# A change to a kernel

A Trainium2 kernel in Tile for eight cores. Each change is traced through the code before it is run; then its result is given, and at the end why.

## The inputs

From the reference program:

~~~python
D_MODEL = 2048
BATCH = 1
SEQ = 128
DEPTH = 2
DEC_BATCH = 1
DEC_SEQ = 512
PAST_LEN = 128
GRID_W = 64
N_HEADS = 16
N_KV_HEADS = 4
HEAD_DIM = 128
GROUP = N_HEADS // N_KV_HEADS
BRANCH = N_HEADS * HEAD_DIM
KV_W = N_KV_HEADS * HEAD_DIM
PROJ_W = 2 * BRANCH + 2 * KV_W
N_MIXERS = 2
N_WINDOW_LAYERS = (DEPTH + 1) // 2
WINDOW = 128
Q_BLOCK = 128
ROPE_THETA = 10000.0
EPS = 1e-6
NEG_INF = -1e30
kernel_name = "hybrid_dit_prefix_window_axial_gqa_step"
_drawn_inputs = setup_float32
def setup_float32(seed: int = 0) -> dict:
    key = jax.random.key(0)
    ks = jax.random.split(key, 14)
    f32 = jnp.float32
    cache_shape = (DEC_BATCH, DEPTH, PAST_LEN, N_KV_HEADS, HEAD_DIM)
    return {
        "x_prompt": jax.random.normal(ks[0], (BATCH, SEQ, D_MODEL), f32),
        "x_sample": jax.random.normal(ks[1], (DEC_BATCH, DEC_SEQ, D_MODEL), f32),
        "c": jax.random.normal(ks[2], (DEC_BATCH, D_MODEL), f32),
        "cache_k": jax.random.normal(ks[3], cache_shape, f32),
        "cache_v": jax.random.normal(ks[4], cache_shape, f32),
        "c_ctx": jax.random.normal(ks[5], (D_MODEL,), f32),
        "norm_g": 1.0 + 0.02 * jax.random.normal(ks[6], (DEPTH, D_MODEL), f32),
        "w_mod": 0.5 * D_MODEL ** -0.5 * jax.random.normal(ks[7], (DEPTH, D_MODEL, 3 * D_MODEL), f32),
        "b_mod": 0.02 * jax.random.normal(ks[8], (DEPTH, 3 * D_MODEL), f32),
        "w_in": D_MODEL ** -0.5 * jax.random.normal(ks[9], (DEPTH, D_MODEL, PROJ_W), f32),
        "q_norm_g": 1.0 + 0.02 * jax.random.normal(ks[10], (DEPTH, HEAD_DIM), f32),
        "k_norm_g": 1.0 + 0.02 * jax.random.normal(ks[11], (DEPTH, HEAD_DIM), f32),
        "sinks": jax.random.normal(ks[12], (N_WINDOW_LAYERS, N_HEADS), f32),
        "w_out": BRANCH ** -0.5 * jax.random.normal(ks[13], (DEPTH, BRANCH, D_MODEL), f32),
    }
def setup_float32(seed=0):
    import zlib
    import numpy as np
    out = dict(_drawn_inputs(seed))
    spreads = {}
    factors = {'cache_k': 5.351,
     'cache_v': 4.281,
     'norm_g': 2.9,
     'q_norm_g': 8.0,
     'k_norm_g': 2.82,
     'sinks': 8.0}
    for name, (base, spread) in spreads.items():
        noise = np.random.default_rng([zlib.crc32(name.encode()), seed]).standard_normal(out[name].shape)
        drawn = base * np.exp(spread * noise) if base else spread * noise
        out[name] = __import__('jax').numpy.asarray(drawn.astype(out[name].dtype))
    for name, factor in factors.items():
        out[name] = (out[name] * factor).astype(out[name].dtype)
    return out
def setup_inputs():
    return {k: jnp.asarray(v).astype(jnp.bfloat16) for k, v in setup_float32(0).items()}
~~~

## The kernel

This version passes the check below. Lines that stand in the diff are not repeated here, as marked.

~~~python
import math
import numpy as np
import ml_dtypes
from concourse import mybir
import concourse.bass as bass
AF = mybir.ActivationFunctionType
ALU = mybir.AluOpType
AX = mybir.AxisListType
BF = mybir.dt.bfloat16
F32 = mybir.dt.float32
HF = mybir.dt.float16
P = 128
NC8 = 8
KT = 16
NCH = 5
EPS = 1e-6
NEG = -1e30
def input_shard_spec():
    r8 = ("core_a", "core_b", "hbm")
    r4 = ("core_a", "core_b")
    return {
        "x_prompt": (None, None, r8),
        "x_sample": (None, None, r8),
        "norm_g": (None, r8),
        "sinks": (None, r8),
        "cache_k": (None, None, None, r4, None),
        "cache_v": (None, None, None, r4, None),
        "w_out": (None, None, r8),
    }
def _consts():
    row = np.repeat(np.arange(8), 64).astype(np.float32)
    col = np.tile(np.arange(64), 8).astype(np.float32)
    inv = (np.float32(10000.0) ** (-np.arange(32, dtype=np.float32) / np.float32(32))).astype(np.float32)
    ang = np.stack([row[:, None] * inv, col[:, None] * inv], axis=1)
    cos, sin = np.cos(ang), np.sin(ang)
    t = np.stack([cos, sin, -sin], axis=0)
    t = t.reshape(3, 4, P, 64).transpose(2, 0, 1, 3).reshape(P, 3 * 4 * 64)
    i = np.arange(P)
    ident = np.eye(P, dtype=np.float32)
    prev = np.where(i[None, :] >= i[:, None], 0.0, NEG)
    nxt = np.where(i[None, :] <= i[:, None], 0.0, NEG)
    m = np.concatenate([ident, prev, nxt], axis=1)
    return np.ascontiguousarray(t.astype(np.float32)), np.ascontiguousarray(m.astype(ml_dtypes.bfloat16))
def kernel(tc, ins, outs):
    nc = tc.nc
    pid = nc.sync.partition_id()
    cs_np, m_np = _consts()
    cs_d = nc.inline_tensor(cs_np, name="rope_tab")
    m_d = nc.inline_tensor(m_np, name="mask_tab")
    def after(ins_, *deps):
        for d in deps:
            tc.add_manual_dep(
                ins_.ins, d.ins.name,
                mybir.DependencyInfo(mybir.DependencyClass.Sync, mybir.DependencyReason.DATA),
                reason="load pacing",
            )
    with (
        tc.sbuf_pool(name="const", bufs=1) as cp,
        tc.sbuf_pool(name="wt", bufs=1) as wp,
        tc.sbuf_pool(name="xch", bufs=1) as xp,
        tc.sbuf_pool(name="act", bufs=1) as ap_,
        tc.sbuf_pool(name="wk", bufs=2) as wk,
        tc.psum_pool(name="ps", bufs=1) as pp,
    ):
        h_all = [xp.tile([P, NC8, 2 * P], HF, name=f"hT_{c}") for c in range(NCH)]
        y_all = [xp.tile([P, NC8, 2 * P], HF, name=f"yT_{c}") for c in range(NCH)]
        hT = [h_all, h_all]
        yT = [y_all, y_all]
        ssq0_all = xp.tile([NC8, NCH * P], F32, name="ssq0_all")
        ssq1_all = [xp.tile([NC8, P], F32, name=f"ssq1_all{c}") for c in range(NCH)]
# ... lines 71 to 83 stand in the diff
            rows = cp.tile([48, P], BF, name="rows")
            nc.sync.dma_start(out=rows[0:16, :], in_=ins["c"][0].rearrange("(k p) -> k p", p=P))
            nc.sync.dma_start(out=rows[16:32, :], in_=ins["c_ctx"].rearrange("(k p) -> k p", p=P))
            nc.sync.dma_start(out=rows[32:36, :], in_=ins["norm_g"].rearrange("l (h p) -> (l h) p", p=P))
            for l in range(2):
                nc.sync.dma_start(
                    out=rows[36 + 6 * l : 42 + 6 * l, :],
                    in_=ins["b_mod"][l].rearrange("(w r) -> w r", w=3)[:, bass.ds(pid * 256, 256)].rearrange(
# ... lines 92 to 117 stand in the diff
                ds = []
                if "z" in what and l not in wz:
                    wz[l] = wp.tile([P, KT, 256], BF, name="wz")
                if "q" in what:
                    ds.append(nc.sync.dma_start(out=wq[l][:, r, 0:256], in_=src[:, r, bass.ds(pid * 256, 256)]))
                if "k" in what:
                    ds.append(nc.sync.dma_start(out=wq[l][:, r, 256:384], in_=src[:, r, bass.ds((pid // 2) * 128 + 4096, 128)]))
                    ds.append(nc.sync.dma_start(out=wq[l][:, r, 384:512], in_=src[:, r, bass.ds((pid // 2) * 128 + 4608, 128)]))
                if "z" in what:
                    ds.append(nc.sync.dma_start(out=wz[l][:, r, :], in_=src[:, r, bass.ds(pid * 256 + 2048, 256)]))
                for d in ds:
                    after(d, *deps)
            def load_wo(l, deps=()):
                src = ins["w_out"][l].rearrange("(k p) c -> p k c", p=P)
                wo[l] = wp.tile([P, KT, 256], BF, name="wo")
# ... lines 133 to 139 stand in the diff
            kctx = cp.tile([P, 2, P], BF, name="kctx")
            vctx = cp.tile([P, 2, P], BF, name="vctx")
            for k in range(0, KT, 4):
                load_win(0, k, 4, what="qk")
            nc.sync.dma_start(out=cst[:], in_=cs_d[:, :].rearrange("p (a b c) -> p a b c", a=3, b=4))
            for l in range(2):
                nc.sync.dma_start(out=gb[l][:, 0, :], in_=ins["q_norm_g"][l : l + 1, :].broadcast_to([P, P]))
                nc.sync.dma_start(out=gb[l][:, 1, :], in_=ins["k_norm_g"][l : l + 1, :].broadcast_to([P, P]))
            nc.sync.dma_start(out=snk[:], in_=ins["sinks"][0:1, :].broadcast_to([P, 2]))
# ... lines 149 to 156 stand in the diff
            nc.vector.memset(eps2[:, 1:2], 128.0 * EPS)
            nc.vector.memset(eps2[:, 2:3], 1.0)
            idh = cp.tile([P, P], HF, name="idh")
            nc.vector.tensor_copy(idh[:], ident)
            ones_b = cp.tile([P, P], BF, name="ones_b")
            nc.vector.memset(ones_b[:], 1.0)
            ones_f = cp.tile([NC8, P], F32, name="ones_f")
            nc.vector.memset(ones_f[:], 1.0)
            def ps(tag="pj", dt=HF):
                if tag == "pj":
                    return pp.tile([P, 512], F32, name="pj", bufs=2)
                if tag == "S":
                    return pp.tile([P, 1024], F32, name="S", bufs=2)
                if tag == "pt":
                    return pp.tile([P, 1024], dt, name="pt", bufs=1)
                if tag == "o":
                    return pp.tile([P, 512], F32, name="o", bufs=1)
            pt = ps("pt", BF)
            nc.tensor.transpose(pt[:, 0:48], rows[:], ident[0:48, 0:48])
            vec = cp.tile([P, 48], F32, name="vec")
            nc.vector.tensor_copy(vec[:], pt[:, 0:48])
            th_c = cp.tile([P, 32], F32, name="th_c")
            nc.vector.tensor_scalar(th_c[:], vec[:, 0:32], -80.0, None, op0=ALU.max)
            nc.scalar.activation(th_c[:], th_c[:], AF.Exp, scale=-1.0)
            nc.scalar.activation(th_c[:], th_c[:], AF.Ln, bias=eps2[:, 2:3])
            nc.scalar.activation(th_c[:], th_c[:], AF.Exp, scale=-1.0)
            sc = cp.tile([P, KT, 2], HF, name="sc")
            nc.vector.tensor_tensor(
                sc[:].rearrange("p k s -> p s k"), th_c[:].rearrange("p (s k) -> p s k", s=2),
                vec[:, 0:32].rearrange("p (s k) -> p s k", s=2), op=ALU.mult
            )
            x0T = ap_.tile([P, 2, NCH * P], BF, name="x0T")
            for g in range(0, 10, 5):
                pt = ps("pt", BF)
                for j in range(5):
                    nc.tensor.transpose(pt[:, j * P : (j + 1) * P], xtok[:, j, (g // 5) * P : (g // 5 + 1) * P], ident)
                nc.vector.tensor_copy(x0T[:, g // 5, :], pt[:, 0 : 5 * P])
            sq0 = ap_.tile([P, 2, NCH * P], BF, name="sq0")
            for h in range(2):
                nc.scalar.activation(sq0[:, h, :], x0T[:, h, :], AF.Square)
            row0 = cp.tile([1, NCH * P], F32, name="row0")
            for a, b in ((0, 512), (512, 640)):
                pr = ps()
                for h in range(2):
                    nc.tensor.matmul(pr[0:1, 0 : b - a], ones_b[:, 0:1], sq0[:, h, a:b], start=h == 0, stop=h == 1)
                nc.vector.tensor_copy(row0[:, a:b], pr[0:1, 0 : b - a])
            bcast(ssq0_all[:], row0[:], "R p f -> S (R p) f")
            modv = {}
            def mod_gemv(l, whichs):
                pm = ps("o")
                for i, (w, h) in enumerate([(w, h) for w in whichs for h in range(2)]):
                    src = wm[l, 2] if w == 2 else wm[l, 0]
                    off = (0 if w == 2 else w * 256) + h * P
                    for k in range(KT):
                        nc.tensor.matmul(
                            pm[:, 2 * i : 2 * i + 2], src[:, k, off : off + P], sc[:, k, :], start=k == 0, stop=k == KT - 1
                        )
                n = 2 * len(whichs)
                m = cp.tile([P, n, 2], F32, name=f"mod{l}_{whichs[0]}")
                b0 = 36 + 6 * l + 2 * whichs[0]
                nc.vector.tensor_tensor(
                    m[:], pm[:, 0 : 2 * n].rearrange("p (i s) -> p i s", s=2),
                    vec[:, b0 : b0 + n].unsqueeze(2).broadcast_to([P, n, 2]), op=ALU.add,
                )
                return m
            def mod_ss(l):
                m = mod_gemv(l, (0, 1))
                a = cp.tile([P, 2, 2], F32, name=f"a{l}")
                for h in range(2):
                    gv = vec[:, 32 + 2 * l + h : 33 + 2 * l + h]
                    nc.vector.tensor_scalar(a[:, h, :], m[:, 2 + h, :], 1.0, gv, op0=ALU.add, op1=ALU.mult)
                nc.vector.tensor_scalar(a[:], a[:], math.sqrt(2048.0), None, op0=ALU.mult)
                modv[l] = (a, m)
            def mod_gate(l):
                m = mod_gemv(l, (2,))
                return m
            def rs_from(pss, n, name):
                rs = wk.tile([P, n], F32, name=name, bufs=2 if n == P else 1)
                nc.scalar.activation(rs[:], pss, AF.Ln, bias=eps2[:, 0:1])
                nc.scalar.activation(rs[:], rs[:], AF.Exp, scale=-0.5)
                return rs
            def h_own(l, c, xT, rs):
                a, m = modv[l]
                s = 1 if c == 0 else 0
                ho = wk.tile([P, 2, P], HF, name="ho", bufs=3)
                for h in range(2):
                    t = wk.tile([P, P], F32, name="ho_t", bufs=2)
                    nc.vector.scalar_tensor_tensor(t[:], xT[:, h, :], a[:, h, s : s + 1], rs, op0=ALU.mult, op1=ALU.mult)
                    nc.vector.tensor_scalar(ho[:, h, :], t[:], m[:, h, s : s + 1], None, op0=ALU.add)
                bcast(hT[l][c][:], ho[:].rearrange("p a b -> p (a b)"), "R p f -> S p R f")
            mod_ss(0)
            rsb0 = []
            for a, b in ((0, 512), (512, 640)):
                pr = ps()
                nc.tensor.matmul(pr[:, 0 : b - a], ones_f[:], ssq0_all[:, a:b], start=True, stop=True)
                rsb0.append(rs_from(pr[:, 0 : b - a], b - a, "rs1" if a else "rs0"))
            for c in range(NCH):
                rs = rsb0[0][:, c * P : (c + 1) * P] if c < 4 else rsb0[1][:, 0:P]
                h_own(0, c, x0T[:, :, c * P : (c + 1) * P], rs)
            def tables(l):
                g3 = cp.tile([P, 3, P], F32, name=f"g3_{l}")
                for i in range(2):
                    nc.gpsimd.tensor_copy(g3[:, i, :], gb[l][:, 0, :])
                nc.gpsimd.tensor_scalar(g3[:, 2, :], gb[l][:, 1, :], math.sqrt(128.0), None, op0=ALU.mult)
                ta = cp.tile([P, 4, 3, P], F32, name="ta")
                tb = cp.tile([P, 4, 3, P], F32, name="tb")
                gv = g3[:].rearrange("p h (a x f) -> p h a x f", a=2, x=2)
                for blk in range(4):
                    tav = ta[:, blk].rearrange("p h (a x f) -> p h a x f", a=2, x=2)
                    tbv = tb[:, blk].rearrange("p h (a x f) -> p h a x f", a=2, x=2)
                    for x in range(2):
                        for dst, which, gx in ((tav, 0, x), (tbv, 2 if x == 0 else 1, 1 - x)):
                            cv = cst[:, which, blk, :].rearrange("p (a f) -> p a f", a=2).unsqueeze(1).broadcast_to([P, 3, 2, 32])
                            nc.gpsimd.tensor_tensor(dst[:, :, :, x, :], cv, gv[:, :, :, gx, :], op=ALU.mult)
                return g3, ta, tb
            nsink = cp.tile([P, 2], F32, name="nsink")
            sinkf = cp.tile([P, 2], F32, name="sinkf")
            nc.vector.tensor_copy(sinkf[:], snk[:])
            nc.vector.tensor_scalar(nsink[:], snk[:], -1.0, None, op0=ALU.mult)
            def layer_attn_in(l):
                g3, ta, tb = tables(l)
                st = {}
                st["kT"] = ap_.tile([P, 6, P], HF, name="kT")
                st["v"] = ap_.tile([P, 5, P], HF, name="v")
                st["qT"] = [ap_.tile([P, 2, P], HF, name=f"qT{c}") for c in range(NCH)]
                st["sz"] = [ap_.tile([P, 2, P], BF, name=f"sz{c}") for c in range(NCH)]
                st["r3"] = [ap_.tile([P, 4], F32, name=f"r3_{c}") for c in range(NCH)]
                st["nr"] = [ap_.tile([P, 2], F32, name=f"nr_{c}") for c in range(NCH)]
                kT, v = st["kT"], st["v"]
                pt = ps("pt", BF)
                nc.tensor.transpose(pt[:, 0:P], kctx[:, l, :], ident)
                nc.vector.tensor_copy(kT[:, 5, :], pt[:, 0:P])
# ... lines 289 to 294 stand in the diff
                            start=k == 0, stop=k == KT - 1,
                        )
                    r3 = st["r3"][c]
                    ss = wk.tile([P, 4], F32, name="ss", bufs=2)
                    junk = wk.tile([P, P], BF, name="junk", bufs=2)
                    for i in range(3):
# ... lines 301 to 309 stand in the diff
                        )
                        nc.vector.scalar_tensor_tensor(
                            qk[:, 2, :], pj[:, 256:384], r3[:, 2:3], g3[:, 2, :], op0=ALU.mult, op1=ALU.mult
                        )
# ... lines 314 to 325 stand in the diff
                        m2 = wk.tile([P, 3, P], F32, name="m2", bufs=2)
                        nc.vector.tensor_tensor(
                            m1[:], pj[:, 0:384].rearrange("p (h d) -> p h d", h=3), ta[:, b], op=ALU.mult
                        )
                        pv = pj[:, 0:384].rearrange("p (h x f) -> p h x f", h=6, x=2)
                        tv = tb[:, b].rearrange("p h (a x f) -> p (h a) x f", a=2, x=2)
# ... lines 332 to 340 stand in the diff
                    nc.vector.tensor_copy(st["qT"][c][:].rearrange("p h t -> p (h t)"), pt[:, 0:256])
                    nc.vector.tensor_copy(kT[:, c, :], pt[:, 256:384])
                def zproj(c):
                    pj = ps()
                    for h in range(2):
                        for k in range(KT):
                            last["z", c] = nc.tensor.matmul(
                                pj[:, h * P : (h + 1) * P], wz[l][:, k, h * P : (h + 1) * P],
                                hT[l][c][:, k // 2, (k % 2) * P : (k % 2 + 1) * P],
                                start=k == 0, stop=k == KT - 1,
                            )
                    th = wk.tile([P, 2, 256], F32, name="th", bufs=1)
                    nc.vector.tensor_scalar(th[:, 0, :], pj[:, 0:256], -80.0, None, op0=ALU.max)
# ... lines 354 to 419 stand in the diff
                        nc.tensor.matmul(
                            o[:, 0:256], vv, PT[:, j].rearrange("p h q -> p (h q)"), start=j == 0, stop=j == len(slots) - 1
                        )
# ... lines 423 to 454 stand in the diff
                cs = slice(c * P, (c + 1) * P)
                for o in range(2):
                    nc.vector.scalar_tensor_tensor(
                        x1T[:, o, cs], pj[:, o * P : (o + 1) * P], gate0[:, o, s : s + 1], x0T[:, o, cs], op0=ALU.mult, op1=ALU.add
# ... lines 459 to 485 stand in the diff
                for h in range(2):
                    dg = wk.tile([P, P], HF, name="dg", bufs=2)
                    nc.vector.tensor_scalar(dg[:], ident, gate1[:, h, s : s + 1], None, op0=ALU.mult)
                    nc.tensor.matmul(pg[:, h * P : (h + 1) * P], ones_b[:], dg[:], start=True, stop=True)
                gt = cp.tile([P, 256], F32, name=f"gateb{s}")
                nc.vector.tensor_copy(gt[:], pg[:, 0:256])
                gateb.append(gt)
            x1tok = ap_.tile([P, NCH, 256], HF, name="xtok")
            for c in range(NCH):
                pt = ps("pt")
# ... lines 496 to 505 stand in the diff
                    nc.tensor.matmul(
                        pj[:, 0:256], yT[1][c][:, k // 2, (k % 2) * P : (k % 2 + 1) * P], wo[1][:, k, :],
                        start=k == 0, stop=k == KT - 1,
                    )
                t = wk.tile([P, 256], F32, name="ot", bufs=2)
                nc.vector.tensor_tensor(t[:], pj[:, 0:256], gateb[s][:], op=ALU.mult)
                oo = wk.tile([P, 256], BF, name="oo", bufs=2)
                nc.vector.tensor_tensor(oo[:], t[:], x1tok[:, c, :], op=ALU.add)
# ... lines 514 to 516 stand in the diff
~~~

## The check

Each version is built for the chip and then run in the instruction-level simulator with its race detector on. The run must end, and the outputs must be finite and agree with the reference within bounds. A version can fail by a data race, a semaphore race, a deadlock, NaN or inf, wrong values, a read of memory that it has not written, or a refusal by the build. The simulator fills memory that was never written with NaN and refuses most reads of bytes that still belong to an earlier tile. Tile gives a tile its slot at its first write; tiles of one tag take their slots in the order in which the code first writes them, while other ready work may be reordered; a deadlock over slots is found when the kernel is built.

## Change 1, to the kernel above

~~~diff
--- before.py
+++ after.py
@@ -71,13 +71,19 @@
         kv_all = [xp.tile([P, NC8, 2 * P], BF, name=f"kv_all{l}") for l in range(2)]
         shared = [t[:] for t in h_all + y_all + ssq1_all + kv_all] + [ssq0_all[:]]
         nsem = 1 + 2 * NCH + 2 * NCH + NCH + 2 + NCH
-        with tc.collective(replica_groups=[list(range(8))], shared_outs=shared, sems=nsem) as cc:
+        with (
+            tc.collective(replica_groups=[list(range(8))], shared_outs=shared, sems=nsem) as cc,
+            tc.manual_schedule(engines={mybir.EngineType.PE}),
+        ):
             sem_i = [0]
             def bcast(dst, src, pattern):
                 s = cc.sems[sem_i[0]]
                 sem_i[0] += 1
                 inc = cc.remote_dma_broadcast_einops(dst, src, remote_sem=s, repeat=pattern)
                 cc.wait_inc(s, inc, acquire=[dst])
+            xtok = ap_.tile([P, NCH, 256], BF, name="xtok")
+            nc.sync.dma_start(out=xtok[:, 0, :], in_=ins["x_prompt"][0])
+            nc.sync.dma_start(out=xtok[:, 1:5, :], in_=ins["x_sample"][0].rearrange("(b p) c -> p b c", p=P))
             msk = cp.tile([P, 3 * P], BF, name="msk")
             ident, mprev, mnext = msk[:, 0:P], msk[:, P : 2 * P], msk[:, 2 * P : 3 * P]
             nc.sync.dma_start(out=msk[:], in_=m_d[:, :])
@@ -92,26 +98,27 @@
                         "w (h p) -> w h p", p=P
                     ),
                 )
-            xtok = ap_.tile([P, NCH, 256], BF, name="xtok")
-            nc.sync.dma_start(out=xtok[:, 0, :], in_=ins["x_prompt"][0])
-            nc.sync.dma_start(out=xtok[:, 1:5, :], in_=ins["x_sample"][0].rearrange("(b p) c -> p b c", p=P))
             wm = {}
             wq = [wp.tile([P, KT, 512], BF, name=f"wq{l}") for l in range(2)]
             wz, wo = {}, {}
-            def load_mod(l, whichs, deps=()):
+            def load_mod(l, whichs, deps=(), step=8, depth=0):
+                hist = []
                 src = ins["w_mod"][l].rearrange("(k p) c -> p k c", p=P)
                 if 2 in whichs:
                     wm[l, 2] = wp.tile([P, KT, 256], BF, name="wm_g")
                 else:
                     wm[l, 0] = wp.tile([P, KT, 512], BF, name="wm_s")
                 for w in whichs:
-                    for k in range(0, KT, 8):
+                    for k in range(0, KT, step):
                         if w == 2:
-                            dst = wm[l, 2][:, k : k + 8, :]
+                            dst = wm[l, 2][:, k : k + step, :]
                         else:
-                            dst = wm[l, 0][:, k : k + 8, w * 256 : (w + 1) * 256]
-                        d = nc.sync.dma_start(out=dst, in_=src[:, k : k + 8, bass.ds(pid * 256 + w * 2048, 256)])
+                            dst = wm[l, 0][:, k : k + step, w * 256 : (w + 1) * 256]
+                        d = nc.sync.dma_start(out=dst, in_=src[:, k : k + step, bass.ds(pid * 256 + w * 2048, 256)])
                         after(d, *deps)
+                        if depth and len(hist) >= depth:
+                            after(d, hist[-depth])
+                        hist.append(d)
             def load_win(l, k, n, deps=(), what="qkvz"):
                 src = ins["w_in"][l].rearrange("(k p) c -> p k c", p=P)
                 r = slice(k, k + n)
@@ -133,7 +140,9 @@
                 for k in range(0, KT, 8):
                     d = nc.sync.dma_start(out=wo[l][:, k : k + 8, :], in_=src[:, k : k + 8, :])
                     after(d, *deps)
-            load_mod(0, (0, 1))
+            load_mod(0, (0, 1), step=4, depth=3)
+            for k in range(0, KT, 8):
+                load_win(0, k, 8, what="z")
             cst = cp.tile([P, 3, 4, 64], F32, name="cst")
             gb = [cp.tile([P, 2, P], BF, name=f"gb{l}") for l in range(2)]
             snk = cp.tile([P, 2], BF, name="snk")
@@ -149,8 +158,6 @@
             for l in range(2):
                 nc.sync.dma_start(out=kctx[:, l, :], in_=ins["cache_k"][0, l, :, 0, :])
                 nc.sync.dma_start(out=vctx[:, l, :], in_=ins["cache_v"][0, l, :, 0, :])
-            for k in range(0, KT, 8):
-                load_win(0, k, 8, what="z")
             nc.scalar.preload_act_table_set("natural_log_exp_and_others")
             eps2 = cp.tile([P, 3], F32, name="eps2")
             nc.vector.memset(eps2[:, 0:1], 2048.0 * EPS)
@@ -289,6 +296,7 @@
                 last = {}
                 def qkv(c):
                     pj = ps()
+                    st["pj", c] = pj
                     for k in range(KT):
                         last["qkv", c] = nc.tensor.matmul(
                             pj[:], hT[l][c][:, k // 2, (k % 2) * P : (k % 2 + 1) * P], wq[l][:, k, :],
@@ -301,9 +309,9 @@
                         nc.scalar.activation(junk[:], pj[:, i * P : (i + 1) * P], AF.Square, accum_out=ss[:, i : i + 1])
                     nc.scalar.activation(ss[:, 0:3], ss[:, 0:3], AF.Ln, bias=eps2[:, 1:2])
                     nc.scalar.activation(r3[:, 0:3], ss[:, 0:3], AF.Exp, scale=-0.5)
-                    nc.vector.tensor_scalar(st["nr"][c][:], r3[:, 0:2], -1.0, None, op0=ALU.mult)
                     nc.scalar.activation(v[:, c, :], pj[:, 384:512], AF.Copy)
-                    qk = wk.tile([P, 3, P], HF, name="qk", bufs=2)
+                    qk = wk.tile([P, 3, P], HF, name="qk", bufs=3)
+                    st["qk", c] = qk
                     if c == 0:
                         nc.vector.tensor_tensor(
                             qk[:, 0:2, :], pj[:, 0:256].rearrange("p (h d) -> p h d", h=2), g3[:, 0:2, :], op=ALU.mult
@@ -314,12 +322,7 @@
                         kvo = wk.tile([P, 2, P], BF, name="kvo", bufs=1)
                         nc.gpsimd.tensor_copy(kvo[:, 0, :], qk[:, 2, :])
                         nc.gpsimd.tensor_copy(kvo[:, 1, :], v[:, c, :])
-                        bcast(kv_all[l][:], kvo[:].rearrange("p a b -> p (a b)"), "R p f -> S p R f")
-                        for i in range(2):
-                            nc.sync.dma_start(
-                                out=outs[2 + i][0, l],
-                                in_=kv_all[l][:].rearrange("p (j two) f -> p j two f", two=2)[:, :, 0, i * P : (i + 1) * P],
-                            )
+                        st["kvo"] = kvo
                     else:
                         b = c - 1
                         m1 = wk.tile([P, 3, P], F32, name="m1", bufs=2)
@@ -332,9 +335,19 @@
                         mv = m2[:].rearrange("p h (a x f) -> p (h a) x f", a=2, x=2)
                         for x in range(2):
                             nc.vector.tensor_tensor(mv[:, :, x, :], pv[:, :, 1 - x, :], tv[:, :, x, :], op=ALU.mult)
-                        nc.vector.tensor_tensor(qk[:, 0:2, :], m1[:, 0:2, :], m2[:, 0:2, :], op=ALU.add)
                         nc.vector.tensor_tensor(m1[:, 2, :], m1[:, 2, :], m2[:, 2, :], op=ALU.add)
                         nc.scalar.activation(qk[:, 2, :], m1[:, 2, :], AF.Copy, scale=r3[:, 2:3])
+                        nc.vector.tensor_tensor(qk[:, 0:2, :], m1[:, 0:2, :], m2[:, 0:2, :], op=ALU.add)
+                    nc.vector.tensor_scalar(st["nr"][c][:], r3[:, 0:2], -1.0, None, op0=ALU.mult)
+                def kvout():
+                    bcast(kv_all[l][:], st["kvo"][:].rearrange("p a b -> p (a b)"), "R p f -> S p R f")
+                    for i in range(2):
+                        nc.sync.dma_start(
+                            out=outs[2 + i][0, l],
+                            in_=kv_all[l][:].rearrange("p (j two) f -> p j two f", two=2)[:, :, 0, i * P : (i + 1) * P],
+                        )
+                def tr(c):
+                    qk = st["qk", c]
                     pt = ps("pt")
                     for i in range(3):
                         nc.tensor.transpose(pt[:, i * P : (i + 1) * P], qk[:, i, :], idh[:])
@@ -354,66 +367,77 @@
                     nc.scalar.activation(th[:, 1, :], th[:, 0, :], AF.Exp, scale=-1.0)
                     nc.scalar.activation(th[:, 1, :], th[:, 1, :], AF.Ln, bias=eps2[:, 2:3])
                     nc.scalar.activation(th[:, 1, :], th[:, 1, :], AF.Exp, scale=-1.0)
-                    nc.vector.tensor_tensor(
+                    nc.gpsimd.tensor_tensor(
                         st["sz"][c][:].rearrange("p h t -> p (h t)"), th[:, 1, :], th[:, 0, :], op=ALU.mult
                     )
-                def attn(c):
+                def keys(c):
                     if c == 0:
-                        slots, masks = [0], {}
-                    elif l == 0:
+                        return [0], {}
+                    if l == 0:
                         lo, hi = max(1, c - 1), min(4, c + 1)
-                        slots = list(range(lo, hi + 1)) + [5]
                         masks = {}
                         if c - 1 >= 1:
                             masks[c - 1] = mprev
                         if c + 1 <= 4:
                             masks[c + 1] = mnext
+                        return list(range(lo, hi + 1)) + [5], masks
+                    return [1, 2, 3, 4, 5], {}
+                def smax(c, h):
+                    slots, masks = keys(c)
+                    n = len(slots) * P
+                    S = ps("S")
+                    q = st["qT"][c][:, h, :]
+                    j = 0
+                    while j < len(slots):
+                        s0 = slots[j]
+                        if s0 in masks:
+                            nc.tensor.matmul(S[:, j * P : (j + 1) * P], q, kT[:, s0, :], start=True, stop=False)
+                            nc.tensor.matmul(S[:, j * P : (j + 1) * P], ident, masks[s0], start=False, stop=True)
+                            j += 1
+                            continue
+                        e = j
+                        while e < len(slots) and slots[e] == s0 + (e - j) and slots[e] not in masks and (e // 4) == (j // 4):
+                            e += 1
+                        nc.tensor.matmul(
+                            S[:, j * P : e * P], q, kT[:, s0 : s0 + e - j, :].rearrange("p a b -> p (a b)"),
+                            start=True, stop=True,
+                        )
+                        j = e
+                    rm = wk.tile([P, 4], F32, name="rm", bufs=6)
+                    nc.vector.reduce_max(rm[:, 0:1], S[:, 0:n], axis=AX.X)
+                    if l == 0:
+                        nc.vector.tensor_scalar(
+                            rm[:, 1:2], rm[:, 0:1], st["nr"][c][:, h : h + 1], nsink[:, h : h + 1], op0=ALU.mult, op1=ALU.min
+                        )
                     else:
-                        slots, masks = [1, 2, 3, 4, 5], {}
+                        nc.vector.tensor_scalar(rm[:, 1:2], rm[:, 0:1], st["nr"][c][:, h : h + 1], None, op0=ALU.mult)
+                    Pm = wk.tile([P, 5 * P], HF, name="Pm", bufs=4)
+                    nc.scalar.activation(
+                        Pm[:, 0:n], S[:, 0:n], AF.Exp, bias=rm[:, 1:2], scale=st["r3"][c][:, h : h + 1], accum_out=rm[:, 2:3]
+                    )
+                    if l == 0:
+                        nc.scalar.activation(rm[:, 3:4], sinkf[:, h : h + 1], AF.Exp, bias=rm[:, 1:2])
+                        nc.gpsimd.tensor_tensor(rm[:, 2:3], rm[:, 2:3], rm[:, 3:4], op=ALU.add)
+                    nc.vector.reciprocal(rm[:, 3:4], rm[:, 2:3])
+                    nc.gpsimd.tensor_scalar(Pm[:, 0:n], Pm[:, 0:n], rm[:, 3:4], None, op0=ALU.mult)
+                    st["Pm", c, h] = Pm
+                def ptr(c, h):
+                    slots, _ = keys(c)
                     n = len(slots) * P
-                    PT = wk.tile([P, 5, 2, P], HF, name="PT", bufs=2)
-                    for h in range(2):
-                        S = ps("S")
-                        q = st["qT"][c][:, h, :]
-                        j = 0
-                        while j < len(slots):
-                            s0 = slots[j]
-                            if s0 in masks:
-                                nc.tensor.matmul(S[:, j * P : (j + 1) * P], q, kT[:, s0, :], start=True, stop=False)
-                                nc.tensor.matmul(S[:, j * P : (j + 1) * P], ident, masks[s0], start=False, stop=True)
-                                j += 1
-                                continue
-                            e = j
-                            while e < len(slots) and slots[e] == s0 + (e - j) and slots[e] not in masks and (e // 4) == (j // 4):
-                                e += 1
-                            nc.tensor.matmul(
-                                S[:, j * P : e * P], q, kT[:, s0 : s0 + e - j, :].rearrange("p a b -> p (a b)"),
-                                start=True, stop=True,
-                            )
-                            j = e
-                        rm = wk.tile([P, 4], F32, name="rm", bufs=4)
-                        nc.vector.reduce_max(rm[:, 0:1], S[:, 0:n], axis=AX.X)
-                        if l == 0:
-                            nc.vector.tensor_scalar(
-                                rm[:, 1:2], rm[:, 0:1], st["nr"][c][:, h : h + 1], nsink[:, h : h + 1], op0=ALU.mult, op1=ALU.min
-                            )
-                        else:
-                            nc.vector.tensor_scalar(rm[:, 1:2], rm[:, 0:1], st["nr"][c][:, h : h + 1], None, op0=ALU.mult)
-                        Pm = wk.tile([P, 5 * P], HF, name="Pm", bufs=3)
-                        nc.scalar.activation(
-                            Pm[:, 0:n], S[:, 0:n], AF.Exp, bias=rm[:, 1:2], scale=st["r3"][c][:, h : h + 1], accum_out=rm[:, 2:3]
-                        )
-                        if l == 0:
-                            nc.scalar.activation(rm[:, 3:4], sinkf[:, h : h + 1], AF.Exp, bias=rm[:, 1:2])
-                            nc.vector.tensor_tensor(rm[:, 2:3], rm[:, 2:3], rm[:, 3:4], op=ALU.add)
-                        nc.vector.reciprocal(rm[:, 3:4], rm[:, 2:3])
-                        nc.vector.tensor_scalar(Pm[:, 0:n], Pm[:, 0:n], rm[:, 3:4], None, op0=ALU.mult)
-                        pt = ps("pt")
-                        for j in range(len(slots)):
-                            nc.tensor.transpose(pt[:, j * P : (j + 1) * P], Pm[:, j * P : (j + 1) * P], idh[:])
-                        nc.vector.tensor_copy(
-                            PT[:, 0 : len(slots), h, :], pt[:, 0:n].rearrange("p (j q) -> p j q", q=P)
-                        )
+                    if h == 0:
+                        st["PT", c] = wk.tile([P, 5, 2, P], HF, name="PT", bufs=2)
+                    PT, Pm = st["PT", c], st["Pm", c, h]
+                    pt = ps("pt")
+                    for j in range(len(slots)):
+                        nc.tensor.transpose(pt[:, j * P : (j + 1) * P], Pm[:, j * P : (j + 1) * P], idh[:])
+                    src = pt[:, 0:n].rearrange("p (j q) -> p j q", q=P)
+                    if h == 0:
+                        nc.vector.tensor_copy(PT[:, 0 : len(slots), h, :], src)
+                    else:
+                        nc.scalar.activation(PT[:, 0 : len(slots), h, :], src, AF.Copy)
+                def pv(c):
+                    slots, _ = keys(c)
+                    PT = st["PT", c]
                     o = ps("o")
                     for j, s0 in enumerate(slots):
                         vv = vctx[:, l, :] if s0 == 5 else v[:, s0, :]
@@ -423,32 +447,35 @@
                     yo = wk.tile([P, 256], HF, name="yo", bufs=3)
                     nc.vector.tensor_tensor(yo[:], o[:, 0:256], st["sz"][c][:].rearrange("p h t -> p (h t)"), op=ALU.mult)
                     bcast(yT[l][c][:], yo[:], "R p f -> S p R f")
-                return qkv, zproj, attn, last
-            qkv, zproj, attn, last = layer_attn_in(0)
-            for c in range(NCH):
-                qkv(c)
-            d0 = last["qkv", 0]
-            load_mod(0, (2,), deps=[d0])
-            load_wo(0, deps=[last["qkv", 1]])
-            zproj(0)
-            attn(0)
-            load_mod(1, (0, 1), deps=[last["qkv", 3]])
-            for c in range(1, NCH):
-                zproj(c)
-                attn(c)
+                def run(text):
+                    for tok in text.split():
+                        f, a = tok[0], [int(x) for x in tok[1:]]
+                        {"Q": qkv, "T": tr, "Z": zproj, "S": smax, "X": ptr, "V": pv}[f](*a)
+                return run, kvout, last
+            run, kvout, last = layer_attn_in(0)
+            run("Z0 Z1 Z2 Z3 Z4 Q0 Q1 T0 S00 S01")
+            load_mod(0, (2,), deps=[last["z", 4]])
+            load_wo(0, deps=[last["z", 4]])
+            load_mod(1, (0, 1), deps=[last["qkv", 0]])
+            run("Q2 T1 X00 X01 V0")
+            kvout()
+            run("Q3 T2 S10 S11")
+            for k in range(0, KT, 4):
+                load_win(1, k, 4, what="z" if k == 99 else "qk", deps=[last["qkv", 2 if k < 8 else 3]])
+            run("Q4 T3 X10 S20 X11 V1 S21")
             gate0 = mod_gate(0)
-            for k in range(0, KT, 4):
-                load_win(1, k, 4, what="qk", deps=[last["z", 1 if k < 8 else 2]])
+            run("T4 X20 S30 X21 V2 S31")
             mod_ss(1)
+            run("X30 S40 X31 V3 S41")
             x1T = ap_.tile([P, 2, NCH * P], F32, name="x1T")
             x1b = ap_.tile([P, 2, NCH * P], HF, name="sq0")
-            lastO = None
-            for c in range(NCH):
+            o0 = {}
+            def O0(c):
                 s = 1 if c == 0 else 0
                 pj = ps()
                 for o in range(2):
                     for k in range(KT):
-                        lastO = nc.tensor.matmul(
+                        o0["last", c] = nc.tensor.matmul(
                             pj[:, o * P : (o + 1) * P], wo[0][:, k, o * P : (o + 1) * P],
                             yT[0][c][:, k // 2, (k % 2) * P : (k % 2 + 1) * P], start=k == 0, stop=k == KT - 1,
                         )
@@ -459,27 +486,49 @@
                     )
                 sq = wk.tile([P, 2, P], BF, name="sq1", bufs=2)
                 nc.scalar.activation(sq[:], x1T[:, :, cs], AF.Square)
-                nc.scalar.activation(x1b[:, :, cs], x1T[:, :, cs], AF.Copy)
+                nc.gpsimd.tensor_copy(x1b[:, :, cs], x1T[:, :, cs])
+                o0["sq", c] = sq
+            def R0(c):
                 pr = ps("o")
+                sq = o0["sq", c]
                 for o in range(2):
                     nc.tensor.matmul(pr[0:1, 0:P], ones_b[:, 0:1], sq[:, o, :], start=o == 0, stop=o == 1)
                 row = wk.tile([1, P], F32, name="row1", bufs=2)
                 nc.vector.tensor_copy(row[:], pr[0:1, 0:P])
                 bcast(ssq1_all[c][:], row[:], "R p f -> S (R p) f")
+            def B0(c):
                 pr2 = ps("o")
                 nc.tensor.matmul(pr2[:, 0:P], ones_f[:], ssq1_all[c][:], start=True, stop=True)
                 rs = rs_from(pr2[:, 0:P], P, "rs1")
-                h_own(1, c, x1T[:, :, cs], rs[:])
-                if c == 0:
-                    for k in range(0, KT, 8):
-                        load_win(1, k, 8, what="z", deps=[lastO])
-                if c == 1:
-                    load_mod(1, (2,), deps=[lastO])
+                h_own(1, c, x1T[:, :, c * P : (c + 1) * P], rs[:])
+            O0(0)
+            run("X40")
+            O0(1)
+            R0(0)
+            run("X41 V4")
+            O0(2)
+            R0(1)
+            B0(0)
+            for k in range(0, KT, 8):
+                load_win(1, k, 8, what="z", deps=[last["z", 4]])
+            load_mod(1, (2,), deps=[o0["last", 0]])
+            O0(3)
+            R0(2)
+            B0(1)
+            O0(4)
+            R0(3)
+            B0(2)
             load_wo(1)
-            qkv, zproj, attn, last = layer_attn_in(1)
-            for c in range(NCH):
-                qkv(c)
+            run, kvout, last = layer_attn_in(1)
+            run("Q0")
+            R0(4)
+            B0(3)
+            run("Q1 T0")
+            B0(4)
+            run("Q2 T1 S00 S01 Z0 Q3 T2 X00 X01 V0")
+            kvout()
             gate1 = mod_gate(1)
+            run("Q4 T3 Z1 T4 S10")
             gateb = []
             for s in range(2):
                 pg = ps("o")
@@ -496,10 +545,7 @@
                 for h in range(2):
                     nc.tensor.transpose(pt[:, h * P : (h + 1) * P], x1b[:, h, c * P : (c + 1) * P], idh[:])
                 nc.vector.tensor_copy(x1tok[:, c, :], pt[:, 0:256])
-            for c in range(NCH):
-                zproj(c)
-                attn(c)
-            for c in range(NCH):
+            def O1(c):
                 s = 1 if c == 0 else 0
                 pj = ps()
                 for k in range(KT):
@@ -514,3 +560,11 @@
                 bcast(h_all[c][:].bitcast(BF), oo[:], "R p f -> S p R f")
                 dst = outs[0][0] if c == 0 else outs[1][0, (c - 1) * P : c * P, :]
                 nc.sync.dma_start(out=dst, in_=h_all[c][:].bitcast(BF).rearrange("p r f -> p (r f)"))
+            run("S11 Z2 X10 S20 X11 V1 S21 Z3 X20 S30 X21 V2 S31 Z4 X30 S40 X31 V3 S41")
+            O1(0)
+            run("X40")
+            O1(1)
+            run("X41 V4")
+            O1(2)
+            O1(3)
+            O1(4)
~~~

### Trace

1. Hunks in order.
 - `tc.manual_schedule` for PE is opened: tensor instructions now run in written order.
 - `xtok` and its two loads move to the front.
 - `load_mod` gains `step`, `depth` and `hist`.
 - The layer 0 `wz` load moves ahead of the small tables.
 - `qkv` stores `pj`, `qk`, `kvo`; `qk` goes to 3 bufs; `nr` is written later; the kv broadcast moves into `kvout`, the transposes into `tr`.
 - The `sz` multiply moves to GpSimd.
 - `attn` splits into `smax`, `ptr`, `pv`; `rm` goes to 6 bufs, `Pm` to 4; the `rm` add and `Pm` scaling move to GpSimd, and half of the PT copies to ScalarE.
 - A `run` string orders the stages; load deps change.
 - Layer 0 output splits into `O0`, `R0`, `B0`; the `x1b` copy moves to GpSimd.
 - Layer 1 and `O1` are interleaved the same way.

2. PSUM: `pj` 2 banks, `S` 2×2, `pt` one (1024 two-byte elements), `o` one. Eight in all, unchanged. No tag is added.

3. SBUF grows by 768 (`qk`) + 1280 (`Pm`) + 64 (`rm`, padded). In bytes per partition:
 - wp: 32768 + 8192 + 8192 + 16384 + 8192 = 73728.
 - xp: 20480 + 20480 + 2560 + 2560 + 8192 = 54272.
 - ap_: `xtok`, `x0T`, `sq0` 7680, `kT` 1536, `v` 1280, `qT` 2560, `sz` 2560, `r3` and `nr` 320, `x1T` 5120 = 21056.
 - cp: about 27840, of which `ta`/`tb` 12288, `cst` 3072, `g3` 3072, `row0` 2560, `gateb` 2048.
 - wk: `rs0` 2048, `rs1` 1024, `ho` 1536, `ho_t` 1024, `ss` 64, `junk` 512, `qk` 2304, `kvo` 512, `m1` and `m2` 6144, `th` 2048, `rm` 192, `Pm` 5120, `PT` 5120, `yo` 1536, `sq1` 1024, `row1` 1024, `dg` 512, `ot` 2048, `oo` 1024 = 34816.
 The total is 211712. The Trainium skill's SBUF page gives about 208 KiB usable. It fits with about 1,200 bytes to spare, unless the builder takes more of its own.

4. Can fixed PE order demand a tile before its data is produced later on PE? Layer 0: `Z0 Z1 Z2 Z3 Z4 Q0 Q1 T0 S00 S01`. `S00` needs `qT[0]` and `kT[0]`, both from `T0`. `S10` uses slots 1, 2, 5: `T1` and `T2` precede it, and slot 5 is filled in `layer_attn_in`. `S20` (slots 1, 2, 3, 5) follows `T3`; `S30` (2, 3, 4, 5) follows `T4`; `S40` comes later. Every `V` follows both of its `X` and has its `v` from an earlier `Q`. `V0` has `sz0` from `Z0`.

5. Layer 1: `Q0` needs `h` of chunk 0, from `B0(0)`, which is earlier. `Q1` and `Q2` follow `B0(1)` and `B0(2)`; `B0(3)` precedes `Q1`, `B0(4)` precedes `Q2`, so `Q3` and `Q4` are served. `S10` needs keys 1 to 5 and comes after `T4`. `Z1` precedes `V1`, and `Z2`, `Z3`, `Z4` precede their `V`. `O0(4)` follows `V4`; `O1(0)` follows `V0`.

6. Do slots run out along that order?
 - `qk`: Q0, Q1 live, T0 frees one before Q2; at most 2 of 3.
 - `Pm`: S10, S11, X10, S20, X11, S21; at most 2 of 4.
 - `PT`: X40, then X41 and V4; at most 1 or 2.
 - `sq1` (2 bufs): O0(0), O0(1), R0(0), O0(2), R0(1), O0(3), R0(2), O0(4), R0(3), R0(4). O0(2) comes after R0(0) frees the first slot, O0(4) after R0(2).
 - `pj`, `S`, `pt` and `o` are each drained by readers written before the next holder needs the slot.
 The written order is itself a feasible order, so no cycle appears.

7. Weight slots of one buffer. `wm_s` for layer 1 follows the `mod_ss(0)` matmuls. `wz` for layer 1 is loaded after every layer 0 `Z`, with `deps=[last["z", 4]]`, and `last` is still layer 0's there. `wm_g` comes after `mod_gate(0)`. `load_wo(1)` is written after `O0(4)`. With `step=4, depth=3`, the fourth load waits on the first: a backward edge only. Each dep named in the loads (`"z", 4`, `"qkv", 0/2/3`, `o0["last", 0]`) already exists when read.

8. Remote overwrite: `hT` is `[h_all, h_all]`, so another core's layer 1 broadcast lands in a buffer this core reads in layer 0. That core's `h_own(1, c)` needs `ssq1_all[c]`, which includes this core's `R0(c)`. That rests on `O0(c)`, on `yT[0][c]`, on this core's `V(c)`, which uses `sz[c]` and `qT[c]`, hence `Z(c)` and `Q(c)`. The reads come first through a chain of waits.

9. The same question for `y_all[c]`: a remote layer 1 `V(c)` needs `Z(c)` on `h(1, c)` from this core, sent after its `R0(c)`, after its `O0(c)` read. For `O1(c)` into `h_all[c]`: it needs this core's layer 1 `V(c)`, after its `Z(c)` and `Q(c)`. `kv_all` is separate per layer. Closed for every c, including 0.

10. Semaphores: 1 + 10 (`h`) + 10 (`y`) + 5 (`ssq1`) + 2 (`kvout` once per layer) + 5 (`O1`) = 33, equal to `nsem`. Each index serves one broadcast, and each core assigns it in the same code order.

11. Operands: GpSimd cannot touch PSUM, per the Trainium skill's PSUM page. The moved ops use `th`, `sz`, `rm`, `Pm`, `x1T`, `x1b`, all SBUF. The ScalarE PT copy reads two-byte PSUM, which is allowed, and writes SBUF.

12. Names and values: inside `qkv`, `pv = pj[...]` is local, so the function `pv` in `run` is not shadowed. `kvo` is filled in `Q0`, before `kvout`, and its one slot is reused only in layer 1's `Q0`. `nr` is written before `smax`. The sum in `rm[:, 2:3]` is completed before `reciprocal` overwrites column 3, through tracked accesses. The arithmetic is the same.

13. No fault is found. The riskiest new access is the layer 1 broadcast into `h_all` under the new order, closed by `R0(c)` feeding `ssq1_all[c]` before any `h_own(1, c)`. The remaining doubt is the about 1,200 bytes of SBUF slack. The forecast is a pass.

Verdict before the run: it passes the check (chance of passing: 83 in 100).

### Result

The version passed the check.

## Why change 1 passed

A near version read memory that it had not written, or went out of bounds:

~~~text
concourse.bass_interp.WorkerFailure: Worker process crashed during simulation: 1 (exit code 1), 2 (exit code 1), 3 (exit code 1), 4 (exit code 1), 5 (exit code 1), 6 (exit code 1), 7 (exit code 1), 8 (exit code 1)
Worker 1 raised RuntimeError: Attempt to read data for sbuf tensor kT_393 (id: 71) accessed memory that's uninitialized
(The other workers' errors are in this exception's `raised`, and on stderr.)
~~~

From that version to this one:

~~~diff
--- before.py
+++ after.py
@@ -460,13 +460,12 @@
             run("Q2 T1 X00 X01 V0")
             kvout()
-            run("S10")
-            run("Q3 T2 S11 S20 X10")
+            run("Q3 T2 S10 S11")
             for k in range(0, KT, 4):
                 load_win(1, k, 4, what="z" if k == 99 else "qk", deps=[last["qkv", 2 if k < 8 else 3]])
-            run("Q4 X11 V1 T3 S21 S30 X20")
+            run("Q4 T3 X10 S20 X11 V1 S21")
             gate0 = mod_gate(0)
-            run("T4 S31 X21 V2")
+            run("T4 X20 S30 X21 V2 S31")
             mod_ss(1)
-            run("S40 X30 S41 X31 V3")
+            run("X30 S40 X31 V3 S41")
             x1T = ap_.tile([P, 2, NCH * P], F32, name="x1T")
             x1b = ap_.tile([P, 2, NCH * P], HF, name="sq0")
~~~

The place that could most easily have broken is key order. In layer 0, `smax` for chunk 1 builds slots 1, 2, 5 from `lo, hi = max(1, c - 1), min(4, c + 1)`, so it reads `kT[:, 2]`, which only `tr(2)` fills through `nc.vector.tensor_copy(kT[:, c, :], pt[:, 256:384])`. Likewise S20 needs T3 and S30 needs T4.

This version writes `run("Q3 T2 S10 S11")`, then T3 before S20 and T4 before S30; S40 uses slots 3, 4, 5, all ready.

The near version ran `S10` alone before `Q3 T2`, `S20` before `T3`, and `S30` before `T4`. A read gets its dependency from earlier accesses in code order, so a later copy into that slot cannot feed it. `kT` already had its slot, from slots 0, 1 and 5, and nothing refused the order at build; slot 2 was simply unwritten. The message names `kT` as uninitialized; it does not name the pair, but S10 on slot 2 is likely, being first in the PE order.

Deciding rule, from the code and the message: each windowed score must be written after the transposes of every key slot it reads, the next chunk's included. Behaviour on a chip was not run.

The trace in hindsight. The forecast was right. Step 4 decided it: it listed S10 on slots 1, 2, 5 with T1 and T2 before it, S20 after T3 and S30 after T4, exactly the orders the near version broke. The recount agrees: 211712 bytes of SBUF, 33 semaphores. The pass settles the doubt over about 1,200 bytes of SBUF slack as far as the build goes. Step 13 named the `h_all` broadcast as riskiest, while the near version's fault was in the key order that step 4 had closed.

To carry over. When a fused attention stage is split into stages issued from an order string, list for each score stage every key slot it reads, the following chunk's included, and check that the stage writing each slot stands earlier in the string.
